# A change to a kernel

A Trainium2 kernel in Tile. Each change is traced through the code before it is run; then its result is given, and at the end why.

## The inputs

From the reference program:

~~~python
D_MODEL = 1024
BATCH = 1
SEQ = 512
DEPTH = 2
GRID_W = 64
CTX_LEN = 256
EPS = 1e-6
F32 = jnp.float32
W_SSM = 256
SSM_GROUP = 16
SSM_GROUPS = W_SSM // SSM_GROUP
SSM_STATE = 64
W_LRU = 256
LRU_BLOCKS = 8
LRU_BLOCK = W_LRU // LRU_BLOCKS
LRU_CONV = 4
LRU_PAD = (2, 1)
LRU_C = 8.0
DA_HEADS = 4
DA_HEAD = 32
DA_VDIM = 2 * DA_HEAD
W_DA = DA_HEADS * DA_VDIM
ROPE_BASE = 10000.0
Q_BLOCK = 128
LAMBDA_INIT_BASE = 0.8
LAMBDA_INIT_AMP = 0.6
LAMBDA_INIT_RATE = 0.3
GLA_HEADS = 4
GLA_DK = 32
GLA_DV = 64
W_GLA = GLA_HEADS * GLA_DV
GLA_RANK = 16
GLA_TAU = 16.0
GLA_CHUNK = 64
N_BRANCH = 4
W_BRANCH = 256
D_FF = 2816
FFN_CONV = 3
FFN_PAD = (1, 1)
IN_TOTAL = sum(s for _, s in IN_LAYOUT)
ALL_PIECES = tuple(n for n, _ in IN_LAYOUT)
CTX_STATE_PIECES = ('ssm_u', 'lru_x', 'da_k', 'da_v', 'gla_k', 'gla_v', 'gla_a')
kernel_name = 'hybrid_gated_s5_rglru_diffattn_gla_dit'
~~~

The reference program's inputs, by name, type and shape:

~~~text
x: float32 [1, 512, 1024]
c: float32 [1, 1024]
ctx: float32 [1, 256, 1024]
c_ctx: float32 [1024]
w_ada: float32 [2, 1024, 6144]
b_ada: float32 [2, 6144]
norm1_g: float32 [2, 1024]
norm2_g: float32 [2, 1024]
w_in: float32 [2, 1024, 6432]
ssm_lam_re: float32 [2, 2, 16, 64]
ssm_lam_im: float32 [2, 2, 16, 64]
ssm_log_step: float32 [2, 2, 16]
ssm_b_re: float32 [2, 2, 16, 64, 16]
ssm_b_im: float32 [2, 2, 16, 64, 16]
ssm_c_re: float32 [2, 2, 16, 16, 64]
ssm_c_im: float32 [2, 2, 16, 16, 64]
ssm_d: float32 [2, 256]
ssm_w_glu: float32 [2, 256, 256]
lru_conv_w: float32 [2, 4, 256]
lru_conv_b: float32 [2, 256]
lru_wr: float32 [2, 2, 8, 32, 32]
lru_br: float32 [2, 2, 256]
lru_wi: float32 [2, 2, 8, 32, 32]
lru_bi: float32 [2, 2, 256]
lru_lam: float32 [2, 2, 256]
da_q_norm: float32 [2, 32]
da_k_norm: float32 [2, 32]
da_lam: float32 [2, 4, 32]
da_out_norm: float32 [2, 64]
gla_wa2: float32 [2, 2, 16, 128]
gla_ba: float32 [2, 2, 128]
gla_out_norm: float32 [2, 64]
w_branch: float32 [2, 4, 256, 1024]
w_out: float32 [2, 1024, 1024]
w_up: float32 [2, 1024, 5632]
ffn_conv_w: float32 [2, 3, 2816]
ffn_conv_b: float32 [2, 2816]
w_down: float32 [2, 2816, 1024]
~~~

## The kernel

This version passes the check below. Parts that the changes do not touch are left out, as marked.

~~~python
import math
from contextlib import ExitStack, nullcontext
import concourse.bass as bass
import concourse.tile as tile
from concourse import mybir
from concourse._compat import with_exitstack
F32 = mybir.dt.float32
F32R = mybir.dt.float32r
I32 = mybir.dt.int32
AF = mybir.ActivationFunctionType
ALU = mybir.AluOpType
AX = mybir.AxisListType
PSUM = bass.MemoryType.PSUM
DRAM = bass.MemoryType.DRAM
P = 128
D = 1024
KT = 8
NLAT = 512
NCTX = 256
T = NLAT + NCTX
DEPTH = 2
DFF = 2816
FT = DFF // P
EPS = 1e-6
LRU_C = 8.0
DA_HEAD = 32
GLA_DK = 32
NCH = T // 8
LN2_HI = 0.693145751953125
LN2_LO = 1.42860676533018e-06
TWO_PI = (6.28125, 0.0019350051879882812, 3.019916e-07)
MAGIC = 12582912.0
MIXER_FIRST = 1000000
PREP_LAST = 2000
DA_AHEAD = 2
EARLY = 6
VEC = (('b_ada', 48), ('norm1', 8), ('norm2', 8), ('ffn_w', 66), ('ffn_b', 22),
       ('lru_cw', 8), ('lru_cb', 2), ('lru_br', 4), ('lru_bi', 4), ('lru_lam', 4),
       ('q_g', 1), ('k_g', 1), ('da_out', 1), ('gla_ba', 2), ('gla_out', 1), ('da_lam', 4),
       ('lam_re', 16), ('lam_im', 16), ('log_step', 16))
VOFF = {}
NV = 0
for _n, _s in VEC:
    VOFF[_n] = (NV, _s)
    NV += _s
ORDER = ('x', 'cT', 'w_ada', 'w_in', 'w_v', 'w_ga', 'w_branch', 'w_out', 'w_up', 'w_down', 'vec',
         's5_b', 's5_c', 's5_d', 'w_glu', 'lru_w', 'gla_wa2', 'consts', 'masks', 'rope', 'cmask')
CONST = (('ident', 128), ('ones', 1), ('bo32', 128), ('bo64', 128), ('eye16', 16), ('sel', 2), ('hm', 4))
COFF = {}
NC = 0
for _n, _s in CONST:
    COFF[_n] = (NC, _s)
    NC += _s
def f32(ap):
    return ap.bitcast(F32)
@with_exitstack
def backbone(ctx, tc, xT, cT, w_ada, w_in, w_v, w_ga, w_branch, w_out, w_up, w_down, vec,
             s5_b, s5_c, s5_d, w_glu, lru_w, gla_wa2, consts, masks, rope, cmask, out, dbg=None):
    nc = tc.nc
    dbg = dbg or {}
    cpool = ctx.enter_context(tc.tile_pool(name="const", bufs=1))
    hp = ctx.enter_context(tc.tile_pool(name="hp", bufs=1))
    wp = ctx.enter_context(tc.tile_pool(name="wp", bufs=3))
    gp_ = ctx.enter_context(tc.tile_pool(name="gp", bufs=25))
    sp = ctx.enter_context(tc.tile_pool(name="sp", bufs=3))
    dp = ctx.enter_context(tc.tile_pool(name="dp", bufs=1, space=DRAM))
    psum = ctx.enter_context(tc.tile_pool(name="psum", bufs=1, space=PSUM))
    def X(name):
        return gp_.tile([P, T], F32, tag="xa", name=name, bufs=8)
    def Y(name, dt=F32):
        return gp_.tile([P, T], dt, tag="y", name=name, bufs=4)
    def Z(name, shape=None, dt=F32):
        return gp_.tile(shape or [P, T], dt, tag="z", name=name, bufs=8)
    def G(name, shape=None, dt=F32):
        return gp_.tile(shape or [P, T], dt, tag="m", name=name, bufs=8)
    def H(name, shape=None, dt=F32):
        return gp_.tile(shape or [P, 512], dt, tag="h", name=name, bufs=6)
    def Q(name, shape=None, dt=F32):
        return gp_.tile(shape or [P, 256], dt, tag="q", name=name, bufs=5)
    def S(name, n, dt=F32, bufs=2):
        return sp.tile([P, n], dt, tag=name, name=name, bufs=bufs)
    def PF(name):
        return psum.tile([P, 512], F32, tag="f", name=name, bufs=3)
    def PS(name):
        return psum.tile([P, 512], F32, tag="s", name=name, bufs=2)
    def P3(name):
        return psum.tile([P, 3, 512], F32, tag="w", name=name, bufs=1)
    def dump(name, ap):
        if name in dbg:
            n = ap.shape[1] if name[1:2] in "hx" or name[0] in "h" else ap.shape[1]
            if "1_" in name and name[0] != "h":
                n = NLAT
            nc.sync.dma_start(dbg[name][:, :n], ap[:, :n])
    c_raw = cpool.tile([P, KT, 2], F32, name="c_raw")
    nc.sync.dma_start(c_raw, cT)
    vt = [cpool.tile([P, NV], F32, name=f"vec{l}") for l in range(DEPTH)]
    for l in range(DEPTH):
        nc.sync.dma_start(vt[l], vec[l])
    cst = cpool.tile([P, NC], F32, name="cst")
    nc.sync.dma_start(cst, consts)
    def C(n):
        o, s = COFF[n]
        return cst[:, o:o + s]
    msk = cpool.tile([P, 2, P], I32, name="msk")
    ident = C('ident')
    epsc = cpool.tile([P, 1], F32, name="epsc")
    nc.vector.memset(epsc, EPS)
    tiny = cpool.tile([P, 1], F32, name="tiny")
    nc.vector.memset(tiny, 1e-30)
    def V(l, name):
        o, n = VOFF[name]
        return vt[l][:, o:o + n]
    cs = cpool.tile([P, KT, 32], F32, name="cs")
    nc.vector.memset(cs, 0.0)
    csig = cpool.tile([P, KT, 2], F32, name="csig")
# ... lines 116 to 118 left out
    for l in range(DEPTH):
        t = cpool.tile([P, 3, 4], F32, name=f"lru_s{l}")
        nc.scalar.activation(t[:, 0, :], V(l, 'lru_lam'), AF.Abs)
        lru_s.append([t[:, i, :] for i in range(3)])
    for l in range(DEPTH):
        nc.scalar.activation(lru_s[l][0], lru_s[l][0], AF.Exp, scale=-1.0)
    for l in range(DEPTH):
        nc.scalar.activation(lru_s[l][0], lru_s[l][0], AF.Ln, bias=1.0)
    for l in range(DEPTH):
        hsc, hbr, hbi = lru_s[l]
        nc.vector.tensor_scalar_min(hbr, V(l, 'lru_lam'), 0.0)
# ... lines 130 to 133 left out
    LAT = (0, NLAT)
    CTX = (NLAT, T)
    last = [None]
    def load_raw(src, nk=KT, cols=P, tag="wraw"):
        t = wp.tile([P, nk, cols], F32, tag=tag, name="wraw", bufs=3)
        last[0] = nc.sync.dma_start(t, src).ins
        return t
    def after():
        return tc.issue_after(last[0])
    def load_split(src, nk=KT, cols=P):
        raw = load_raw(src, nk, cols)
        hi = wp.tile([P, nk, cols], F32R, tag="whi", name="whi", bufs=3)
        lo = wp.tile([P, nk, cols], F32R, tag="wlo", name="wlo", bufs=3)
        nc.scalar.copy(hi, raw)
        nc.vector.tensor_sub(lo, raw, f32(hi))
        return hi, lo
    def split(u, hi, lo, lo_t, hi_t, scale=None, eng=None):
        if scale is None:
            nc.scalar.copy(hi[:, lo_t:hi_t], u[:, lo_t:hi_t])
            nc.vector.tensor_sub(lo[:, lo_t:hi_t], u[:, lo_t:hi_t], f32(hi[:, lo_t:hi_t]))
        else:
            nc.scalar.activation(hi[:, lo_t:hi_t], u[:, lo_t:hi_t], AF.Copy, scale=scale)
            nc.vector.scalar_tensor_tensor(lo[:, lo_t:hi_t], u[:, lo_t:hi_t], scale, f32(hi[:, lo_t:hi_t]),
                                           op0=ALU.mult, op1=ALU.subtract)
    def proj(name, w, act, sg, use, c0=0, cut=None):
        whi, wlo = w
        n = len(act)
        for (a, b) in sg:
            ps = PF(name)
            step = cut or b - a
            for c in range(a, b, step):
                d = c + step
                for k in range(n):
                    hi, lo = act[k]
                    for (wt, x_, st, sp_) in ((whi, hi, k == 0, False), (whi, lo, False, False),
                                              (wlo, hi, False, k == n - 1)):
                        nc.tensor.matmul(ps[:, c - a:d - a], wt[:, k, c0:c0 + P], x_[:, c:d], start=st, stop=sp_)
            use(ps[:, 0:b - a], a, b)
    def proj_all(name, loads, act, parts, use, tail=2):
        n = len(loads)
        ws = {}
        for m in range(n - tail):
            w = load_split(*loads[m])
            proj(name, w, act, parts, lambda ps, a, b: use(m, ps, a, b))
        ws = [load_split(*loads[m]) for m in range(n - tail, n)]
        for pt in parts:
            for i, m in enumerate(range(n - tail, n)):
                proj(name, ws[i], act, [pt], lambda ps, a, b: use(m, ps, a, b))
    def proj_tok(l, which, h, name):
        vt_ = [Z(f"{name}{i}", [P, 3, 256]) for i in range(2)]
        w2 = [load_split(w_v[l, which][:, 4 * i:4 * i + 4, :], nk=4, cols=256) for i in range(2)]
        for tt in range(T // P):
            ps = PF("ps_v" + name)
            for k in range(KT):
                hi, lo = h[k]
                whi, wlo = w2[k // 4]
                for (a, wt, st, sp_) in ((hi, whi, k == 0, False), (lo, whi, False, False), (hi, wlo, False, k == KT - 1)):
                    nc.tensor.matmul(ps[:, 0:256], a[:, tt * P:(tt + 1) * P], wt[:, k % 4, :], start=st, stop=sp_)
            nc.scalar.copy(vt_[tt // 3][:, tt % 3, :], ps[:, 0:256])
        return vt_
    def mmf(name, terms, sg, use):
        for (a, b) in sg:
            ps = PS(name)
            for i, (lhsT, rhs) in enumerate(terms):
                nc.tensor.matmul(ps[:, 0:b - a], lhsT, rhs[:, a:b], start=i == 0, stop=i == len(terms) - 1)
            use(ps[:, 0:b - a], a, b)
    mods = [cpool.tile([P, 48, 2], F32, name=f"mod{l}") for l in range(DEPTH)]
    def ada(l, pairs, first=False):
        mod = mods[l]
        def close(pr, ps, sb, prev):
            if ps is None:
                ps = PF("ps_ac")
            for j in range(2):
                with tc.issue_after(prev) if prev is not None else nullcontext():
                    nc.tensor.matmul(ps[:, 2 * P + 2 * j:2 * P + 2 * j + 2], sb[:, j * P:(j + 1) * P], C('sel'),
                                     start=True, stop=True)
            b0 = pr // KT * 2 * KT + pr % KT
            b = slice(b0, b0 + KT + 1, KT)
            nc.vector.tensor_tensor(mod[:, b, :], ps[:, 2 * P:2 * P + 4].rearrange("p (a b) -> p a b", b=2),
                                    V(l, 'b_ada')[:, b].unsqueeze(2).broadcast_to([P, 2, 2]), op=ALU.add)
        pend = None
        for i, pr in enumerate(pairs):
            ps = PF("ps_ada")
            for j in range(2):
                raw = load_raw(w_ada[l, pr, j], nk=4, cols=2 * P, tag=("wraw", "whi", "wlo")[(2 * i + j) % 3] if first else "wraw")
                for g in range(4):
                    mi = nc.tensor.matmul(ps[32 * g:32 * g + 32, 0:2 * P], cs[:, 4 * j + g, :], raw[:, g, :],
                                          start=j == 0, stop=j == 1, tile_position=(0, 32 * g))
                if j == 0 and first:
                    yield mi.ins
            if first:
                sb = gp_.tile([P, 2 * P], F32, tag="gate", name="adas", bufs=2)
            else:
                sb = S("adas", 2 * P)
            nc.scalar.copy(sb, ps[:, 0:2 * P])
            if first:
                if pend is not None:
                    close(*pend, mi.ins)
                pend = (pr, ps, sb)
                yield mi.ins
            else:
                yield
                close(pr, ps, sb, None)
                yield
        if pend is not None:
            close(*pend, None)
    FIRST = range(KT)
    REST = range(KT, 3 * KT)
    def norm_mod(l, x, g, sh, sc, parts, marks=(None, None)):
        mod = mods[l]
        A = S("modA", 16)
        A3 = A.rearrange("p (k i) -> p k i", i=2)
        for k in range(KT):
            nc.vector.tensor_scalar(A3[:, k, :], mod[:, sc * KT + k, :], 1.0, g[:, k:k + 1], ALU.add, ALU.mult)
        res = []
        for k in range(KT):
            hi = hp.tile([P, T], F32R, tag=f"hh{k}", name="hi")
            lo = hp.tile([P, T], F32R, tag=f"hl{k}", name="lo")
            res.append((hi, lo))
        pn = P3("ps_n")
        acc = None
        for k in range(KT):
            sq = G("sq")
            for (a, b) in parts:
                nc.scalar.activation(sq[:, a:b], x[k][:, a:b], AF.Square)
                if acc is not None:
                    nc.vector.tensor_add(sq[:, a:b], acc[:, a:b], sq[:, a:b])
            acc = sq
            if k == KT - 1:
                warm = S("n_warm", 1)
                nc.scalar.activation(warm, sq[:, 0:1], AF.Sqrt)
        ms, rs, nw = S("n_ms", 6), S("n_rs", 6), S("n_nw", 6)
        pr = {}
        for i, (a, b) in enumerate(parts):
            t0, t1 = a // P, b // P
            pt = pn[:, 0, :] if i == 0 else PS("ps_n")
            for t in range(t0, t1):
                with tc.issue_after(marks[0]) if marks[0] is not None else nullcontext():
                    nc.tensor.matmul(pt[:, t:t + 1], acc[:, t * P:(t + 1) * P], C('ones'), start=True, stop=True)
            mv, rv, nv = ms[:, t0:t1], rs[:, t0:t1], nw[:, t0:t1]
            nc.vector.tensor_scalar(mv, pt[:, t0:t1], 1.0 / D, EPS, ALU.mult, ALU.add)
            nc.scalar.activation(rv, mv, AF.Sqrt)
            nc.vector.reciprocal(rv, rv)
            nc.vector.tensor_mul(nv, rv, rv)
            nc.vector.tensor_mul(nv, nv, mv)
            nc.vector.tensor_scalar(nv, nv, -0.5, 1.5, ALU.mult, ALU.add)
            nc.vector.tensor_mul(rv, rv, nv)
            pb = PS("ps_n") if i else None
            for t in range(t0, t1):
                pr[t] = (pb if i else pn[:, 1 + t // 4, :], (t - t0) % 4 * P)
                with tc.issue_after(marks[1]) if marks[1] is not None else nullcontext():
                    nc.tensor.matmul(pr[t][0][:, pr[t][1]:pr[t][1] + P], rs[:, t:t + 1].broadcast_to([P, P]), ident,
                                     start=True, stop=True)
        for (a, b) in parts:
            cuts = [(max(a, c), min(b, d), i) for i, (c, d) in enumerate((LAT, CTX)) if max(a, c) < min(b, d)]
            for k in range(KT):
                hi, lo = res[k]
                full = G("full")
                for (c, d, i) in cuts:
                    pb, o = pr[c // P]
                    nc.vector.tensor_mul(full[:, c:d], x[k][:, c:d], pb[:, o:o + d - c])
                    nc.scalar.activation(full[:, c:d], full[:, c:d], AF.Identity, scale=A3[:, k, i:i + 1],
                                         bias=mod[:, sh * KT + k, i:i + 1])
                nc.scalar.copy(hi[:, a:b], full[:, a:b])
                nc.vector.tensor_sub(lo[:, a:b], full[:, a:b], f32(hi[:, a:b]))
        return res
    def group_rstd(src, bo, n, sg, name):
        a, b = sg[0][0], sg[-1][1]
        sq = G(name + "sq")
        nc.scalar.activation(sq[:, a:b], src[:, a:b], AF.Square)
        r = G(name + "rs")
        def use(ps, a, b):
            nc.scalar.activation(r[:, a:b], ps, AF.Ln, bias=epsc, scale=1.0 / n)
        mmf(name + "ss", [(bo, sq)], sg, use)
        nc.scalar.activation(r[:, a:b], r[:, a:b], AF.Exp, scale=-0.5)
        return r
# ... lines 310 to 324 left out
    def cmul(o_re, o_im, a_re, a_im, b_re, b_im, t1, t2, neg_im=False):
        tt = nc.vector.tensor_tensor
        tt(t1, a_re, b_re, op=ALU.mult)
        tt(t2, a_im, b_im, op=ALU.mult)
        tt(o_re, t1, t2, op=ALU.subtract)
        tt(t1, a_re, b_im, op=ALU.mult)
        tt(t2, a_im, b_re, op=ALU.mult)
        tt(o_im, t1, t2, op=ALU.add)
    s5w = []
    for l in range(DEPTH):
        s5w.append(dict(
            win=dp.tile([2, 2, P, 8 * P], F32, name=f"s5win{l}"),
            wout=dp.tile([2, 2, P, 8 * P], F32, name=f"s5wout{l}"),
            k=dp.tile([2, P, 240], F32, name=f"s5k{l}"),
            ph=dp.tile([2, 2, P, 8 * NCH], F32, name=f"s5ph{l}"),
            r8=cpool.tile([P, 16], F32, name=f"s5r8{l}")))
    def first():
        return tc.high_priority(offset=MIXER_FIRST)
    def s5_prep(l):
        W = s5w[l]
# ... lines 345 to 367 left out
        pw = sp.tile([P, 2, 9, 16], F32, tag="p_pw", name="p_pw", bufs=1)
# ... lines 369 to 383 left out
        px = sp.tile([P, 2, 2, 16], F32, tag="p_px", name="p_px", bufs=1)
# ... lines 385 to 406 left out
        for d in range(2):
# ... lines 408 to 413 left out
            L = 1
            cur = 0
            while L < NCH:
# ... lines 417 to 422 left out
                if L < NCH:
                    o = 1 - cur
                    s8 = slice(d * 8, d * 8 + 8)
                    cmul(px[:, o, 0, s8], px[:, o, 1, s8], px[:, cur, 0, s8], px[:, cur, 1, s8],
                         px[:, cur, 0, s8], px[:, cur, 1, s8], t1[:, s8], t2[:, s8])
# ... lines 428 to 431 left out
        for hf in range(2):
            kps = []
            for d in range(2):
# ... lines 435 to 446 left out
                for g2 in range(2):
                    q = slice(64 * g2, 64 * g2 + 64)
                    v.tensor_copy(bd[q, :, :, 16 * g2:16 * g2 + 16], bb[q])
                yield
# ... lines 451 to 455 left out
                def pwb(ri, n, rev):
                    t = pw[:, ri, 0:n, o:o + 4]
                    t = t.rearrange("p k g -> p g k")
                    if rev:
                        t = t[:, :, ::-1]
                    return t
                for g in range(4):
                    pr = pwb(0, 9, d == 1)[:, g].unsqueeze(2).broadcast_to([P, 9, 16])
                    pi = pwb(1, 9, d == 1)[:, g].unsqueeze(2).broadcast_to([P, 9, 16])
                    cr = Cp[:, 0, g].unsqueeze(1).broadcast_to([P, 9, 16])
                    ci = Cp[:, 1, g].unsqueeze(1).broadcast_to([P, 9, 16])
                    v.tensor_tensor(clr[:, g], cr, pr, op=ALU.mult)
                    v.tensor_tensor(u1[:, g], ci, pi, op=ALU.mult)
                    v.tensor_tensor(cli[:, g], cr, pi, op=ALU.mult)
                    v.tensor_tensor(u2[:, g], ci, pr, op=ALU.mult)
                    if g % 2:
                        yield
# ... lines 473 to 482 left out
                for g in range(4):
                    for ri, cl in ((0, clr), (1, cli)):
                      with first():
                        nc.tensor.matmul(kp[32 * g:32 * g + 32, 0:P], bd[:, ri, g, :],
                                         cl[:, g, k0:k0 + 8, :].rearrange("p k c -> p (k c)"),
# ... lines 488 to 495 left out
                for ri, bl, sgn in ((0, blr, ALU.subtract), (1, bli, ALU.add)):
                    for g in range(4):
                        pr = pwb(0, 8, d == 0)[:, g].unsqueeze(2).broadcast_to([P, 8, 16])
                        pi = pwb(1, 8, d == 0)[:, g].unsqueeze(2).broadcast_to([P, 8, 16])
                        b0 = bb[:, 0, g].unsqueeze(1).broadcast_to([P, 8, 16])
                        b1 = bb[:, 1, g].unsqueeze(1).broadcast_to([P, 8, 16])
                        v.tensor_tensor(bl[:, g], b0, pr if ri == 0 else pi, op=ALU.mult)
                        v.tensor_tensor(u1[:, g], b1, pi if ri == 0 else pr, op=ALU.mult)
                    v.tensor_tensor(bl, bl, u1, op=sgn)
                    yield
                    pt = P3("ps_bt")[:, 0, :]
                    for g in range(4):
                      with first():
                        nc.tensor.transpose(pt[:, g * P:(g + 1) * P], bl[:, g].rearrange("p k c -> p (k c)"), ident)
                    wt = H("wint")
# ... lines 511 to 519 left out
            mi = v.tensor_add(kt[:, 7, :], f3[:, 0, :], b3[:, 7, :])
            with tc.issue_after(mi.ins):
                v.tensor_tensor(dd, dd, C('eye16'), op=ALU.mult)
            v.tensor_add(kt[:, 7, :], kt[:, 7, :], dd)
            nc.gpsimd.dma_start(W['k'][hf], kt.rearrange("p k c -> p (k c)"))
            yield
    def s5_u(l, h, sg_all):
        ud = dp.tile([2, 8, 16, 8, NCH], F32, name=f"s5u{l}")
        for i in range(2):
            w = load_split(w_in[l, 0 * 2 + i])
            us = Z("us", [P, 8, NCH])
            def use(ps, a, b):
                nc.scalar.copy(us[:, :, a // 8:b // 8], ps.rearrange("p (j s) -> p s j", s=8))
            proj("ps_u", w, h, sg_all, use)
            nc.sync.dma_start(ud[i].rearrange("g c s j -> (g c) (s j)"), us.rearrange("p s j -> p (s j)"))
        return ud
    def s5_mix(l, ud, lat_only):
        W = s5w[l]
        e = NLAT if lat_only else T
        nj = e // 8
        U = [Z(f"U{i}", [P, 8, NCH]) for i in range(2)]
        for i in range(2):
            nc.sync.dma_start(U[i], ud[i].rearrange("g c s j -> (c s) g j"))
        yd = dp.tile([2, 8, 16, 2, 4, NCH], F32, name=f"s5y{l}")
        pieces = [[(slice(1, 33), slice(64, 96)), (slice(33, 96), slice(0, 63))],
                  [(slice(1, 96), slice(95, 0, -1))]]
        outs = [[(slice(0, 64), slice(32, 96)), (slice(64, 96), slice(0, 32))],
                [(slice(0, 96), slice(95, None, -1))]]
        v = nc.vector
        fl = lambda t: t.rearrange("p g n -> p (g n)")
        def pair(name):
            t = G(name, [P, 2, 4, NCH])
            return t, t[:, 0], t[:, 1]
# ... lines 553 to 592 left out
        def readout(hf, hs):
# ... lines 594 to 600 left out
            for g in range(4):
                tt_ = Q("toep", [P, 2, P])
                for g2 in range(2):
                    kv = W['k'][hf, g * 32 + g2 * 16:g * 32 + g2 * 16 + 16, 7 * 16:7 * 16 + P]
                    kv = bass.AP(kv.tensor, kv.offset, [kv.ap[0], (-16, 8), kv.ap[1]])
                    nc.sync.dma_start(tt_[:, g2, :], kv)
                toep.append(tt_)
            py = [PS("ps_y") for _ in range(2)]
            prev = [None, None]
            for g in range(4):
                for g2 in range(2):
                    gi = (hf * 4 + g) * 2 + g2
                    q = slice(64 * g2, 64 * g2 + 64)
                    pv = py[g2][:, g * NCH:(g + 1) * NCH]
                    with (tc.issue_after(prev[g2]) if prev[g2] is not None else nullcontext()):
                        for d in (1, 0):
                            for ri in range(2):
                                nc.tensor.matmul(pv, wo[d * 2 + ri][q, g * P:(g + 1) * P], hs[d][ri][q, g, :],
                                                 start=d == 1 and ri == 0, stop=False)
                        mi = nc.tensor.matmul(pv, toep[g][:, g2, :], U[gi // 8][:, gi % 8, :], start=False, stop=True)
                    prev[g2] = mi.ins
            ysb = G("ysb", [P, 2, 4, NCH])
            for g2 in range(2):
# ... lines 624 to 637 left out
            yf = G("yf", [P, 8, NCH])
            nc.sync.dma_start(yf[:, :, :nj], yd[i].rearrange("t c a g j -> (c a g) t j")[:, :, :nj])
            z = G("s5z")
            nc.scalar.activation(z[:, :e].rearrange("p (j t) -> p t j", t=8), yf[:, :, :nj], AF.Gelu_apprx_tanh)
            zs.append(z)
        wg = H("wglu", [P, 2, 256])
        nc.sync.dma_start(wg, w_glu[l])
        sg = [LAT] if lat_only else [LAT, CTX]
        res = []
        for m in range(2):
            t = G("s5t")
            def use(ps, a, b):
                nc.scalar.activation(t[:, a:b], ps, AF.Tanh, scale=0.5)
            mmf("ps_glu", [(wg[:, k, m * P:(m + 1) * P], zs[k]) for k in range(2)], sg, use)
            v.scalar_tensor_tensor(t[:, :e], t[:, :e], 1.0, zs[m][:, :e], op0=ALU.add, op1=ALU.mult)
            hi, lo = Y("yhi", dt=F32R), Y("ylo", dt=F32R)
            split(t, hi, lo, 0, e, scale=0.5)
            res.append((hi, lo))
            yield
        return res
    def lru_in(l, h, sg_all, sg):
        v = nc.vector
        e = sg[-1][1]
        cw, cb = V(l, 'lru_cw'), V(l, 'lru_cb')
        xcs, gys = [], []
        for i in range(2):
            w = load_split(w_in[l, 2 + i])
            xc = Z("xc")
            def use(ps, a, b):
                nc.scalar.activation(xc[:, a:b], ps, AF.Identity, scale=cw[:, i * 4 + 2:i * 4 + 3], bias=cb[:, i:i + 1])
                for k, off in ((0, -2), (1, -1), (3, 1)):
                    lo_, hi_ = max(a, a - off), min(b, b - off)
                    v.scalar_tensor_tensor(xc[:, lo_:hi_], ps[:, lo_ + off - a:hi_ + off - a],
                                           cw[:, i * 4 + k:i * 4 + k + 1], xc[:, lo_:hi_], op0=ALU.mult, op1=ALU.add)
            proj("ps_lx", w, h, sg_all, use)
            xcs.append(xc)
        for i in range(2):
            w = load_split(w_in[l, 4 + i])
            gy = Z("gy")
            proj("ps_ly", w, h, sg, lambda ps, a, b: nc.scalar.activation(gy[:, a:b], ps, AF.Gelu_apprx_tanh))
            gys.append(gy)
        return xcs, gys
    def lru_mix(l, xcs, gys, lat_only):
        v = nc.vector
        e = NLAT if lat_only else T
        hsc, hbr, hbi = lru_s[l]
        res = []
        for i in range(2):
            hsum = None
            for d in range(2):
                c = d * 2 + i
                wt = sp.tile([P, 2, P], F32, tag="lruw", name="lruw", bufs=2)
                nc.sync.dma_start(wt, lru_w[l, d, i])
                tr, ti, a, th = G("tr"), G("ti"), G("la"), G("lth")
                dst = (tr, ti)
                bb_ = (hbr, hbi)
                for j in range(2):
                    pw_ = PS("ps_ri")
                    nc.tensor.matmul(pw_, wt[:, j, :], xcs[i][:, 0:NLAT], start=True, stop=True)
                    nc.scalar.activation(dst[j][:, 0:NLAT], pw_, AF.Tanh, scale=0.5, bias=bb_[j][:, c:c + 1])
                pw_ = PS("ps_ri")
                for j in range(2):
                    nc.tensor.matmul(pw_[:, j * NCTX:(j + 1) * NCTX], wt[:, j, :], xcs[i][:, NLAT:T], start=True, stop=True)
                for j in range(2):
                    nc.scalar.activation(dst[j][:, NLAT:T], pw_[:, j * NCTX:(j + 1) * NCTX], AF.Tanh, scale=0.5,
                                         bias=bb_[j][:, c:c + 1])
                nc.scalar.activation(th, tr, AF.Tanh, scale=hsc[:, c:c + 1], bias=hsc[:, c:c + 1])
                nc.scalar.activation(a, tr, AF.Exp, scale=hsc[:, c:c + 1], bias=hsc[:, c:c + 1])
                nc.scalar.activation(tr, a, AF.Square)
                v.scalar_tensor_tensor(th, tr, 1.0, th, op0=ALU.add, op1=ALU.mult)
                nc.scalar.activation(th, th, AF.Sqrt, scale=-0.25, bias=tiny)
                v.scalar_tensor_tensor(ti, ti, 1.0, xcs[i], op0=ALU.add, op1=ALU.mult)
                v.tensor_mul(ti, ti, th)
                hh = G("lh")
                if d == 0:
                    v.tensor_tensor_scan(hh[:, NLAT:T], a[:, NLAT:T], ti[:, NLAT:T], 0.0, ALU.mult, ALU.add)
                    v.tensor_tensor_scan(hh[:, 0:NLAT], a[:, 0:NLAT], ti[:, 0:NLAT], hh[:, T - 1:T], ALU.mult, ALU.add)
                    hsum = hh
                else:
                    v.tensor_tensor_scan(hh[:, ::-1], a[:, ::-1], ti[:, ::-1], 0.0, ALU.mult, ALU.add)
                    v.tensor_add(hsum[:, :e], hsum[:, :e], hh[:, :e])
                yield
            v.tensor_mul(hsum[:, :e], hsum[:, :e], gys[i][:, :e])
            hi, lo = Y("yhi", dt=F32R), Y("ylo", dt=F32R)
            split(hsum, hi, lo, 0, e)
            res.append((hi, lo))
            yield
        return res
    def da_qk(l, h, i, sg_all, sg):
        qk = []
        for which, base, s_ in (("q", 6, sg), ("k", 8, sg_all)):
            w = load_split(w_in[l, base + i])
            z = Z("dz" + which)
            proj("ps_" + which, w, h, s_, lambda ps, a, b: nc.scalar.copy(z[:, a:b], ps))
            qk.append(z)
        return qk
    def da_prep(l, i, qk, sg, qgs, rp):
        v = nc.vector
        stk = []
        for which, z, s_, gain in (("q", qk[0], sg, qgs), ("k", qk[1], [LAT, CTX], V(l, 'k_g'))):
# ... lines 738 to 748 left out
            dd = dp.tile([4, 2, 32, T], F32, name=f"dstk{l}{i}{which}")
# ... lines 750 to 753 left out
    def da_stack(stk, hh, sg):
# ... lines 755 to 769 left out
        return res
    def da_mix(l, qks, vt_, lat_only):
        v = nc.vector
        e = NLAT if lat_only else T
        sg = [LAT] if lat_only else [LAT, CTX]
        lam_init = 0.8 - 0.6 * math.exp(-0.3 * l)
        lp = V(l, 'da_lam')
        pr = S("d_pr", 2)
        v.tensor_mul(pr[:32], lp[:32].rearrange("p (a b) -> p a b", b=2)[:, :, 0],
                     lp[:32].rearrange("p (a b) -> p a b", b=2)[:, :, 1])
        pl = PS("ps_lam")
        nc.tensor.matmul(pl[:, 0:2], C('ones')[:32].broadcast_to([32, P]), pr[:32], start=True, stop=True)
        le = S("d_le", 2)
        nc.scalar.copy(le, pl[:, 0:2])
# ... lines 784 to 822 left out
        def values(hd, qt, k0, l2, ps_):
# ... lines 824 to 830 left out
            for (t0, t1) in (((0, 4), (4, 6)) if k0 == 0 else ((4, 6),)):
# ... lines 832 to 836 left out
                for kt in range(t0, t1):
                    wT[kt] = w_[:, (kt - t0) * P:(kt - t0 + 1) * P]
            rows = slice(64 * (hd % 2), 64 * (hd % 2) + 64)
            po = PS("ps_o")
            for kt in range(k0 // P, 6):
# ... lines 842 to 845 left out
        def finish():
            nonlocal o
            if pend[0][1] == 0 and pend[0][0] % 2 == 0:
                o = G("do")
            values(*pend[0])
            if pend[0][1] == e // P - 1 and pend[0][0] % 2 == 1:
                res.append(da_out(l, o, og, e, sg))
            del pend[0]
# ... lines 854 to 863 left out
    def da_out(l, o, og, e, sg):
        r = group_rstd(o, C('bo64'), 64, sg, "do")
        nc.vector.scalar_tensor_tensor(o[:, :e], o[:, :e], og, r[:, :e], op0=ALU.mult, op1=ALU.mult)
        hi, lo = Y("yhi", dt=F32R), Y("ylo", dt=F32R)
        split(o, hi, lo, 0, e)
        return hi, lo
    def gla_in(l, h, sg_all, sg):
        e = sg[-1][1]
        ga = Z("ga")
        w = load_raw(w_ga[l], cols=32)
        for (a, b) in sg_all:
            ps = PF("ps_ga")
            for k in range(KT):
                hi, lo = h[k]
                g = k % 4
                q = slice(32 * g, 32 * g + 32)
                for x_, st, sp_ in ((hi, k < 4, False), (lo, False, k >= 4)):
                    nc.tensor.matmul(ps[q, 0:b - a], w[:, k, :], f32(x_)[:, a:b], start=st, stop=sp_, tile_position=(0, 32 * g))
            nc.scalar.copy(ga[:, a:b], ps[:, 0:b - a])
        w = load_split(w_in[l, 12])
        q = Z("gq")
        proj("ps_gq", w, h, sg, lambda ps, a, b: nc.scalar.activation(q[:, a:b], ps, AF.Copy, scale=GLA_DK ** -0.5))
        w = load_split(w_in[l, 13])
        k = Z("gk")
        proj("ps_gk", w, h, sg_all, lambda ps, a, b: nc.scalar.copy(k[:, a:b], ps))
        vt_ = proj_tok(l, 1, h, "gv")
        sgs = []
        for i in range(2):
            w = load_split(w_in[l, 16 + i])
            t = Z("gsg")
            def use(ps, a, b):
                nc.scalar.activation(t[:, a:b], ps, AF.Tanh, scale=0.5)
                nc.vector.scalar_tensor_tensor(t[:, a:b], t[:, a:b], 1.0, ps, op0=ALU.add, op1=ALU.mult)
            proj("ps_gg", w, h, sg, use)
            sgs.append(t)
        return ga, q, k, vt_, sgs
    def gla_mix(l, ga, q, k, vt_, sgs, lat_only):
        v = nc.vector
        e = NLAT if lat_only else T
        sg = [LAT] if lat_only else [LAT, CTX]
        wa = Q("g_wa", [P, 2, P])
# ... lines 905 to 912 left out
            def use(ps, a, b):
                nc.scalar.activation(t[:, a:b], ps, AF.Abs, bias=ba[:, d:d + 1])
                v.tensor_scalar(m[:, a:b], ps, ba[:, d:d + 1], 0.0, ALU.add, ALU.min)
# ... lines 916 to 965 left out
        def scores(tt):
            As = []
            for d in range(2):
# ... lines 969 to 975 left out
                A = H("gA")
# ... lines 977 to 990 left out
        def values(tt, A, sb_):
            po = PS("ps_go")
            prev = None
            for pr_ in range(2):
                for cc in range(2):
                    oc = pr_ * P + cc * 64
                    c = tt * 2 + cc
                    with (tc.issue_after(prev) if prev is not None else nullcontext()):
                        for d in range(2):
                            nc.tensor.matmul(po[:, oc:oc + 64],
                                             sb_[d][:, cc, 2 * pr_:2 * pr_ + 2, :].rearrange("p h v -> p (h v)"),
                                             dirs[d][0][:, c * 64:c * 64 + 64], start=d == 0, stop=False)
                        for hh in range(2):
                            h = 2 * pr_ + hh
                            mi = nc.tensor.matmul(po[64 * hh:64 * hh + 64, oc:oc + 64],
                                                  vt_[tt // 3][:, tt % 3, 64 * h:64 * h + 64],
                                                  A[:, h * P + cc * 64:h * P + cc * 64 + 64], start=False, stop=True)
                    prev = mi.ins
            for i in range(2):
                nc.scalar.copy(o[i][:, tt * P:(tt + 1) * P], po[:, i * P:(i + 1) * P])
        pend = None
        for tt in range(e // P):
            nxt = scores(tt)
            if pend is not None:
                values(*pend)
            pend = nxt
            yield
        values(*pend)
# ... lines 1019 to 1027 left out
        return res
    def drain(gen):
        while True:
            try:
                next(gen)
            except StopIteration as s:
                return s.value
    def chain(*gens):
        for g in gens:
            yield from g
    def zipgen(main, fill, n):
        for _ in main:
            for _ in range(n):
                next(fill, None)
            yield
    def weave(main, fill, n=1, flush=True):
        val = None
        while True:
            try:
                next(main)
            except StopIteration as st:
                val = st.value
                break
            for _ in range(n):
                next(fill, None)
        if flush:
            for _ in fill:
                pass
        return val
    def gate(l, b, m, h, sg, t):
        w = load_split(w_in[l, 18 + b * 8 + m])
        proj("ps_g", w, h, sg, lambda ps, a, b: nc.scalar.activation(t[:, a:b], ps, AF.Tanh, scale=0.5))
        return t
    def merge_branch(l, b, h, y, acc, sg, first, gates=()):
        v = nc.vector
        wb = None
        for m in range(KT):
# ... lines 1065 to 1068 left out
            else:
                t = gate(l, b, m, h, sg, gp_.tile([P, T], F32, tag="gate", name="gate", bufs=2))
            if first:
                acc.append(X("acc"))
            def use(ps, a, b):
                dst = acc[m] if first else t
                v.scalar_tensor_tensor(dst[:, a:b], t[:, a:b], 1.0, ps, op0=ALU.add, op1=ALU.mult)
                if not first:
                    v.tensor_add(acc[m][:, a:b], acc[m][:, a:b], t[:, a:b])
            proj("ps_p", wb, y, sg, use, c0=(m % 4) * P)
            yield
    def out_proj(l, acc, x, sg, parts):
        e = sg[-1][1]
        hs = []
        for k in range(KT):
            hi = hp.tile([P, T], F32R, tag=f"hh{k}", name="hi")
            lo = hp.tile([P, T], F32R, tag=f"hl{k}", name="lo")
            split(acc[k], hi, lo, 0, e, scale=0.5)
            hs.append((hi, lo))
        def use(m, ps, a, b):
            i = 0 if a < NLAT else 1
            nc.vector.scalar_tensor_tensor(x[m][:, a:b], ps, mods[l][:, 2 * KT + m, i:i + 1], x[m][:, a:b],
                                           op0=ALU.mult, op1=ALU.add)
        proj_all("ps_wo", [(w_out[l, m],) for m in range(KT)], hs, parts, use)
    def ffn(l, h, x, sg, side):
        e = sg[-1][1]
        v = nc.vector
        groups = [(0, 6), (6, 12), (12, 17), (17, 22)]
        cw, cb = V(l, 'ffn_w'), V(l, 'ffn_b')
        for (f0, f1) in groups:
            us = []
            for f in range(f0, f1):
                wg = load_split(w_up[l, f, 1])
                y = Y("fy")
                def use(ps, a, b):
                    n = b - a
                    nc.scalar.activation(y[:, a:b], ps, AF.Identity, scale=cw[:, f * 3 + 1:f * 3 + 2], bias=cb[:, f:f + 1])
                    v.scalar_tensor_tensor(y[:, a + 1:b], ps[:, 0:n - 1], cw[:, f * 3:f * 3 + 1],
                                           y[:, a + 1:b], op0=ALU.mult, op1=ALU.add)
                    v.scalar_tensor_tensor(y[:, a:b - 1], ps[:, 1:n], cw[:, f * 3 + 2:f * 3 + 3],
                                           y[:, a:b - 1], op0=ALU.mult, op1=ALU.add)
                proj("ps_fg", wg, h, sg, use, cut=256 if f == 0 else None)
                nc.scalar.activation(y[:, :e], y[:, :e], AF.Gelu_apprx_tanh)
                wa = load_split(w_up[l, f, 0])
                proj("ps_fa", wa, h, sg, lambda ps, a, b: v.tensor_mul(y[:, a:b], ps, y[:, a:b]))
                hi, lo = Z("uhi", dt=F32R), G("ulo", dt=F32R)
                split(y, hi, lo, 0, e)
                us.append((hi, lo))
                side()
            def use(m, ps, a, b):
                i = 0 if a < NLAT else 1
                v.scalar_tensor_tensor(x[m][:, a:b], ps, mods[l][:, 5 * KT + m, i:i + 1], x[m][:, a:b],
                                       op0=ALU.mult, op1=ALU.add)
            proj_all("ps_fd", [(w_down[l, m][:, f0:f1, :], f1 - f0) for m in range(KT)], us, sg, use,
                     2 if f1 == FT else 0)
    def mixer(gen):
        with tc.high_priority(offset=MIXER_FIRST):
            return drain(gen)
    x = [X(f"x{k}") for k in range(KT)]
    for k in range(KT):
        nc.sync.dma_start(x[k], xT[k])
    nc.sync.dma_start(msk, masks)
    prep = s5_prep(0)
    next(prep)
    marks = list(ada(0, FIRST, True))
    sg_all = [LAT, CTX]
    for l in range(DEPTH):
        lat_only = l == DEPTH - 1
        sg = [LAT] if lat_only else sg_all
        if l == 0:
            h = norm_mod(l, x, V(l, 'norm1'), 0, 1, [(0, T)], (marks[3], marks[5]))
        else:
            with first():
                h = norm_mod(l, x, V(l, 'norm1'), 0, 1, sg_all)
        for k in range(KT):
            dump(f"h{l}_{k}", f32(h[k][0]))
        if l == 0:
            xd = xT
        else:
            xd = dp.tile([KT, P, T], F32, name="x_spill")
            for k in range(KT):
                nc.gpsimd.dma_start(xd[k][:, :NLAT], x[k][:, :NLAT])
        if l == 0:
            with tc.high_priority(offset=-PREP_LAST):
                drain(prep)
        rest = ada(l, REST)
        acc = []
        li = lru_in(l, h, sg_all, sg)
        yl = mixer(lru_mix(l, *li, lat_only))
        ud = s5_u(l, h, sg_all)
        gi = gla_in(l, h, sg_all, sg)
        yg = mixer(gla_mix(l, *gi, lat_only))
        ys = mixer(s5_mix(l, ud, lat_only))
        drain(zipgen(merge_branch(l, 1, h, yl, acc, sg, True), rest, 1))
        qk0 = da_qk(l, h, 0, sg_all, sg)
        dv = proj_tok(l, 0, h, "dv")
        qk1 = da_qk(l, h, 1, sg_all, sg)
        yd_ = mixer(da_mix(l, (qk0, qk1), dv, lat_only))
        drain(zipgen(merge_branch(l, 3, h, yg, acc, sg, False), rest, 1))
        drain(zipgen(merge_branch(l, 0, h, ys, acc, sg, False), rest, 1))
        early = [gate(l, 2, m, h, sg, H("gate")) for m in range(EARLY if lat_only else 0)]
        drain(zipgen(merge_branch(l, 2, h, yd_, acc, sg, False, early), rest, 1))
        drain(rest)
        for nm, yy in (("yb", yl), ("yd", yg), ("yc", yd_), ("ya", ys)):
            for i in range(2):
                dump(f"{nm}{l}_{i}", f32(yy[i][0]))
        e = sg[-1][1]
        x = [X(f"x{k}") for k in range(KT)]
        with after():
            for k in range(KT):
                nc.sync.dma_start(x[k][:, :e], xd[k][:, :e])
        parts = [(0, 256), (256, NLAT)] if lat_only else sg_all
        out_proj(l, acc, x, sg, parts)
        for k in range(KT):
            dump(f"xm{l}_{k}", x[k])
        with first():
            h = norm_mod(l, x, V(l, 'norm2'), 3, 4, parts)
        if l + 1 < DEPTH:
            nxt = ada(l + 1, FIRST)
            side = lambda: next(nxt, None)
            with tc.high_priority(offset=-PREP_LAST):
                drain(s5_prep(l + 1))
        else:
            side = lambda: None
        ffn(l, h, x, sg, side)
        for k in range(KT):
            dump(f"xo{l}_{k}", x[k])
    for k in range(KT):
        nc.sync.dma_start(out[k], x[k][:, :NLAT])
OUT_SHAPE = (KT, P, NLAT)
def constants():
    import numpy as np
    f = np.float32
    c = {}
    c['ident'] = np.eye(P, dtype=f)
    c['ones'] = np.ones((P, 1), f)
    i = np.arange(P)
    c['bo32'] = (i[:, None] // 32 == i[None] // 32).astype(f)
    c['bo64'] = (i[:, None] // 64 == i[None] // 64).astype(f)
    row = np.repeat(np.arange(NLAT // 64), 64).astype(f)
    col = np.tile(np.arange(64), NLAT // 64).astype(f)
    inv = (1.0 / (10000.0 ** (np.arange(0, 16, 2, dtype=f) / f(16)))).astype(f)
    dd = i % 32
    ang = np.where((dd < 16)[:, None], row[None] * inv[dd % 8][:, None], col[None] * inv[dd % 8][:, None]).astype(f)
    cosn = np.cos(ang).astype(f)
    sinn = (np.sin(ang) * np.where(dd % 16 < 8, -1.0, 1.0)[:, None]).astype(f)
    t = np.arange(T)
    cm = np.broadcast_to((t % 64 != 0).astype(f), (P, T))
    c['eye16'] = (i[:, None] % 16 == np.arange(16)[None]).astype(f)
    c['sel'] = (i[:, None] % 32 == np.arange(2)[None]).astype(f)
    c['hm'] = (i[:, None] // 32 == np.arange(4)[None]).astype(f)
    cc = np.concatenate([c[n] for n, _ in CONST], axis=1)
    j, q = i[:, None], i[None]
    same = j // 64 == q // 64
    m = np.stack([same & (j <= q), same & (j >= q)], axis=1).astype(np.int32)
    return cc, m, np.stack([cosn, sinn]), cm
def pack(inp):
    import numpy as np
    g = {k: np.asarray(v) for k, v in inp.items()}
    L = DEPTH
    A = {}
    tok = np.concatenate([g['x'][0], g['ctx'][0]], axis=0)
    A['xT'] = tok.T.reshape(KT, P, T)
    A['cT'] = np.stack([g['c'][0], g['c_ctx']], axis=-1).reshape(KT, P, 2).transpose(1, 0, 2)
    def blk(w, cols=P):
        _, K, Cc = w.shape
        return w.reshape(L, K // P, P, Cc // cols, cols).transpose(0, 3, 2, 1, 4)
    A['w_ada'] = g['w_ada'].reshape(L, 2, 4, P, 3, 2, KT, P).transpose(0, 4, 6, 1, 3, 2, 5, 7).reshape(L, 24, 2, P, 4, 2 * P)
    wi = g['w_in']
    f = np.arange(256).reshape(2, 8, 16)
    py = f.reshape(2, 4, 2, 16).transpose(0, 3, 2, 1).reshape(-1)
    A['w_in'] = blk(np.concatenate([wi[:, :, :2304], wi[:, :, 2336:]], axis=2))
    A['w_v'] = np.stack([blk(wi[:, :, 1280:1536], 256)[:, 0], blk(wi[:, :, 1792:2048], 256)[:, 0]], axis=1)
    A['w_ga'] = blk(wi[:, :, 2304:2336], 32)[:, 0]
    wb = g['w_branch'].copy()
    wb[:, 0] = wb[:, 0][:, py]
    A['w_branch'] = wb.reshape(L, 4, 2, P, 2, 512).transpose(0, 1, 4, 3, 2, 5)
    A['w_out'] = blk(g['w_out'])
    A['w_up'] = g['w_up'].reshape(L, KT, P, 2, FT, P).transpose(0, 4, 3, 2, 1, 5)
    A['w_down'] = blk(g['w_down'])
    def fm(v):
        return v.reshape(L, -1, P).transpose(0, 2, 1)
    def rep(v):
        return np.tile(v, (1, P // v.shape[1]))[:, :, None]
    def s5v(v):
        return v.reshape(L, 2, 8, P).transpose(0, 3, 1, 2).reshape(L, P, 16)
    lam4 = np.zeros((L, P, 4), np.float32)
    lam4[:, :32] = g['da_lam'].transpose(0, 2, 1)
    parts = {
        'b_ada': fm(g['b_ada']), 'norm1': fm(g['norm1_g']), 'norm2': fm(g['norm2_g']),
        'ffn_w': g['ffn_conv_w'].transpose(0, 2, 1).reshape(L, FT, P, 3).transpose(0, 2, 1, 3).reshape(L, P, 66),
        'ffn_b': fm(g['ffn_conv_b']),
        'lru_cw': g['lru_conv_w'].transpose(0, 2, 1).reshape(L, 2, P, 4).transpose(0, 2, 1, 3).reshape(L, P, 8),
        'lru_cb': fm(g['lru_conv_b']), 'lru_br': fm(g['lru_br'].reshape(L, -1)),
        'lru_bi': fm(g['lru_bi'].reshape(L, -1)), 'lru_lam': fm(g['lru_lam'].reshape(L, -1)),
        'q_g': rep(g['da_q_norm']), 'k_g': rep(g['da_k_norm']), 'da_out': rep(g['da_out_norm']),
        'gla_ba': g['gla_ba'].transpose(0, 2, 1), 'gla_out': rep(g['gla_out_norm']), 'da_lam': lam4,
# ... lines 1266 to 1269 left out
    def s5m(re, im):
        z = np.stack([re, im], axis=2)
        z = z.reshape(L, 2, 2, 2, 4, 2, 64, 16)
        return z.transpose(0, 1, 3, 5, 6, 2, 4, 7).reshape(L, 2, 2, P, 2, 4, 16)
    A['s5_b'] = s5m(g['ssm_b_re'], g['ssm_b_im'])
    A['s5_c'] = s5m(g['ssm_c_re'].transpose(0, 1, 2, 4, 3), g['ssm_c_im'].transpose(0, 1, 2, 4, 3))
    d = g['ssm_d'].reshape(L, 8, 2, 1, 16)
    A['s5_d'] = np.broadcast_to(d, (L, 8, 2, 16, 16)).reshape(L, 2, P, 16).transpose(0, 2, 1, 3)
    A['w_glu'] = g['ssm_w_glu'][:, py][:, :, py].reshape(L, 2, P, 256).transpose(0, 2, 1, 3)
    lw = np.zeros((L, 2, 2, P, 2, P), np.float32)
    for t, nm in enumerate(('lru_wr', 'lru_wi')):
# ... lines 1281 to 1283 left out
    A['lru_w'] = lw
    wa = np.zeros((L, 32, 2, P), np.float32)
    for dd in range(2):
        wa[:, 16 * dd:16 * dd + 16, dd] = g['gla_wa2'][:, dd]
    A['gla_wa2'] = np.tile(wa, (1, 4, 1, 1))
    A['consts'], A['masks'], A['rope'], A['cmask'] = constants()
    return {k: np.ascontiguousarray(v) for k, v in A.items()}
def kernel(**inputs):
# ... lines 1292 to 1299 left out
    for name, a in packed.items():
        arrays[f"in_{name}_dram"] = a
        args.append(nc.dram_tensor(f"in_{name}_dram", a.shape, _mybir.dt.from_np(a.dtype), kind="ExternalInput").ap())
    o = nc.dram_tensor("out_0_dram", OUT_SHAPE, F32, kind="ExternalOutput").ap()
    with _tile.TileContext(nc, schedule_with_timeline_sim=True) as tc:
        backbone(tc, *args, o)
    r = _run(nc, [arrays], core_ids=[0])
    got = r.results[0]["out_0_dram"]
    return _np.ascontiguousarray(got.reshape(D, NLAT).T).reshape(1, NLAT, D)
~~~

## The check

Each version is built for the chip and then run in the instruction-level simulator with its race detector on. The run must end, and the outputs must be finite and agree with the reference within bounds. A version can fail by a data race, a semaphore race, a deadlock, NaN or inf, wrong values, a read of memory that it has not written, or a refusal by the build. The simulator fills memory that was never written with NaN and refuses most reads of bytes that still belong to an earlier tile. Tile gives a tile its slot at its first write; tiles of one tag take their slots in the order in which the code first writes them, while other ready work may be reordered; a deadlock over slots is found when the kernel is built.

## Change 1, to the kernel above

~~~diff
--- before.py
+++ after.py
@@ -34,10 +34,14 @@
 PREP_LAST = 2000
 DA_AHEAD = 2
 EARLY = 6
+FILL1 = 2
+FILL2 = 1
 VEC = (('b_ada', 48), ('norm1', 8), ('norm2', 8), ('ffn_w', 66), ('ffn_b', 22),
        ('lru_cw', 8), ('lru_cb', 2), ('lru_br', 4), ('lru_bi', 4), ('lru_lam', 4),
        ('q_g', 1), ('k_g', 1), ('da_out', 1), ('gla_ba', 2), ('gla_out', 1), ('da_lam', 4),
        ('lam_re', 16), ('lam_im', 16), ('log_step', 16))
+PAIRS = ([(k, KT + k) for k in range(KT)] + [(2 * KT + k, 2 * KT + k + 1) for k in range(0, KT, 2)]
+         + [(3 * KT + k, 4 * KT + k) for k in range(KT)] + [(5 * KT + k, 5 * KT + k + 1) for k in range(0, KT, 2)])
 VOFF = {}
 NV = 0
 for _n, _s in VEC:
@@ -207,8 +211,8 @@
                 with tc.issue_after(prev) if prev is not None else nullcontext():
                     nc.tensor.matmul(ps[:, 2 * P + 2 * j:2 * P + 2 * j + 2], sb[:, j * P:(j + 1) * P], C('sel'),
                                      start=True, stop=True)
-            b0 = pr // KT * 2 * KT + pr % KT
-            b = slice(b0, b0 + KT + 1, KT)
+            b0, b1 = PAIRS[pr]
+            b = slice(b0, b1 + 1, b1 - b0)
             nc.vector.tensor_tensor(mod[:, b, :], ps[:, 2 * P:2 * P + 4].rearrange("p (a b) -> p a b", b=2),
                                     V(l, 'b_ada')[:, b].unsqueeze(2).broadcast_to([P, 2, 2]), op=ALU.add)
         pend = None
@@ -238,7 +242,8 @@
         if pend is not None:
             close(*pend, None)
     FIRST = range(KT)
-    REST = range(KT, 3 * KT)
+    REST = range(KT, 20)
+    LAST = range(20, 24)
     def norm_mod(l, x, g, sh, sc, parts, marks=(None, None)):
         mod = mods[l]
         A = S("modA", 16)
@@ -1153,6 +1158,9 @@
                 drain(prep)
         rest = ada(l, REST)
         acc = []
+        if l > 0:
+            for _ in range(FILL1):
+                next(rest)
         li = lru_in(l, h, sg_all, sg)
         yl = mixer(lru_mix(l, *li, lat_only))
         ud = s5_u(l, h, sg_all)
@@ -1183,14 +1191,14 @@
             dump(f"xm{l}_{k}", x[k])
         with first():
             h = norm_mod(l, x, V(l, 'norm2'), 3, 4, parts)
+        nxt = chain(ada(l, LAST), *([ada(l + 1, FIRST)] if l + 1 < DEPTH else []))
+        for _ in range(FILL2):
+            next(nxt)
         if l + 1 < DEPTH:
-            nxt = ada(l + 1, FIRST)
-            side = lambda: next(nxt, None)
             with tc.high_priority(offset=-PREP_LAST):
                 drain(s5_prep(l + 1))
-        else:
-            side = lambda: None
-        ffn(l, h, x, sg, side)
+        ffn(l, h, x, sg, lambda: next(nxt, None))
+        drain(nxt)
         for k in range(KT):
             dump(f"xo{l}_{k}", x[k])
     for k in range(KT):
@@ -1233,7 +1241,8 @@
     def blk(w, cols=P):
         _, K, Cc = w.shape
         return w.reshape(L, K // P, P, Cc // cols, cols).transpose(0, 3, 2, 1, 4)
-    A['w_ada'] = g['w_ada'].reshape(L, 2, 4, P, 3, 2, KT, P).transpose(0, 4, 6, 1, 3, 2, 5, 7).reshape(L, 24, 2, P, 4, 2 * P)
+    wa = g['w_ada'].reshape(L, 2, 4, P, 6 * KT, P)[:, :, :, :, np.array(PAIRS).reshape(-1)].reshape(L, 2, 4, P, 24, 2, P)
+    A['w_ada'] = wa.transpose(0, 4, 1, 3, 2, 5, 6).reshape(L, 24, 2, P, 4, 2 * P)
     wi = g['w_in']
     f = np.arange(256).reshape(2, 8, 16)
     py = f.reshape(2, 4, 2, 16).transpose(0, 3, 2, 1).reshape(-1)
~~~

### Trace

1. The hunks, in order.
 - Constants: `FILL1 = 2`, `FILL2 = 1`, and `PAIRS`, 24 tuples naming which two of the 48 modulation columns each `w_ada` pair holds.
 - `ada.close`: `b0, b1 = PAIRS[pr]`, then `slice(b0, b1 + 1, b1 - b0)`. It touches `mod` columns, `b_ada` columns and the PF tile.
 - `REST` becomes `range(KT, 20)`, and `LAST = range(20, 24)` is new.
 - Main loop, `l > 0`: two `next(rest)` before `lru_in`. Tags are wraw, f and adas.
 - After norm2: `nxt = chain(ada(l, LAST), ...)`, one `next(nxt)`, `ffn` with a side lambda on `nxt`, then `drain(nxt)`.
 - `pack`: `w_ada` is re-gathered by `PAIRS`.

2. `PAIRS` by index.
 - pr 0..7: (k, 8+k).
 - pr 8..11: (16,17), (18,19), (20,21), (22,23).
 - pr 12..19: (24+k, 32+k).
 - pr 20..23: (40,41), (42,43), (44,45), (46,47).
 The count is 8+4+8+4 = 24, and each of 0..47 appears once. `KT` is defined above `PAIRS` in the printed head, so the name exists.

3. Is the new slice right? For pr=0, `slice(0, 9, 8)` gives 0 and 8. For pr=8, `slice(16, 18, 1)` gives 16 and 17. For pr=19, `slice(31, 40, 8)` gives 31 and 39. For pr=23, `slice(46, 48, 1)` gives 46 and 47. Each selects two columns, so `mod[:, b, :]` is [P, 2, 2], as is the PSUM view `"p (a b) -> p a b"` with b=2. The `b_ada` view uses the same `b`. Its broadcast to [P, 2, 2] holds.

4. Does `pack` agree with that order? The reshape gives (L, 2, 4, P, 48, P). Indexing axis 4 by the flattened 48-entry list keeps the shape, and splitting gives (L, 2, 4, P, 24, 2, P). `transpose(0, 4, 1, 3, 2, 5, 6)` gives (L, 24, 2, P, 4, 2, P), and the final reshape gives (L, 24, 2, P, 4, 256). That is the shape that `load_raw(w_ada[l, pr, j], nk=4, cols=2 * P)` takes: P, 4, 256. The two 128-wide halves are the columns `PAIRS[pr]` in order, matching `close` with j = 0, 1. The later `wa = np.zeros(...)` rebinds the name after this use, which is harmless.

5. Who reads `mods`, and which pairs supply it?
 - norm1 reads 0..15: FIRST.
 - `out_proj` reads `2 * KT + m`, 16..23: pr 8..11, in REST.
 - norm2, called with 3 and 4, reads 24..39: pr 12..19, in REST.
 - `ffn` reads `mods[l][:, 5 * KT + m, i:i + 1]`, 40..47: pr 20..23, now only in LAST.
 `drain(rest)` stands before `out_proj` and norm2, so REST is complete in program order before those reads. The `ffn` read remains to be counted.

6. Count of yields in `ada` with `first=False`. One pair runs the matmuls and `nc.scalar.copy(sb, ps[:, 0:2 * P])`, then `yield`, then `close(pr, ps, sb, None)`, then `yield`. So odd-numbered `next` calls do the matmuls of a pair, and even-numbered calls do its `close`, which is the only write into `mod`. For LAST:
 - call 1: matmuls of pr 20; call 2: write 40, 41;
 - call 3: matmuls of pr 21; call 4: write 42, 43;
 - call 5: matmuls of pr 22; call 6: write 44, 45;
 - call 7: matmuls of pr 23; call 8: write 46, 47.
 Eight calls are needed.

7. How many calls come before the first `ffn` read of these columns? `for _ in range(FILL2): next(nxt)` with FILL2 = 1 makes call 1. Inside `ffn`, `groups = [(0, 6), (6, 12), (12, 17), (17, 22)]`, and `side()` runs once at the end of each f. For the first group f = 0, 1, 2, 3, 4, 5 make calls 2, 3, 4, 5, 6, 7. Then `proj_all("ps_fd", ...)` is traced for the group, with tail 0 because f1 = 6 is not `FT` = 22. Only seven calls have been made. Call 8 falls at the end of f = 6 in the second group.

8. What does the first group's `proj_all` read? Its loop runs m = 0..7, each calling `use(m, ps, a, b)` with `v.scalar_tensor_tensor(x[m][:, a:b], ps, mods[l][:, 5 * KT + m, i:i + 1], ...)`. For m = 0..5 the columns 40..45 were written by calls 2, 4 and 6. For m = 6 the column is 46, and for m = 7 it is 47. Neither has been written.

9. Could another write supply 46 and 47? `mods` are allocated as `cpool.tile([P, 48, 2], F32, name=f"mod{l}")` with no memset in the printed lines. The only printed writer is the `tensor_tensor` in `close`. For layer 0, FIRST and REST wrote 0..39, and nothing earlier touched 46 or 47. Layer 1 has its own tile `mod1`.

10. Could the scheduler move the write ahead of the read? `close` for pr 23 is traced after the reading instruction on the same columns, so Tile records a write-after-read dependency and the write follows the read. Priorities reorder only ready work. The read therefore finds unwritten bytes on every schedule. With the simulator's NaN fill, the scale operand for `x[6]` and `x[7]` is unwritten, and the sums there would become NaN if the run went on.

11. The previous order, for contrast: REST was `range(KT, 3 * KT)` and was drained before `ffn`, so all gate columns existed. The split is what moves pr 23 one call too late; layer 1 has the same count, 1 + 6 = 7.

12. Remaining places.
 - Slots: the `next(nxt)` before `ffn` leaves one PF tile and one `adas` tile live until f = 0's `side()`. PF has 3 slots, and the `proj` tiles of f = 0 rotate through the other two, each released by its `use`. No cycle appears there.
 - FILL1 makes two calls, so pr 8 is matmulled and closed at once and nothing is left held.
 - `rest`: 12 pairs give 24 yields, of which layer 1 spends two early; `next(fill, None)` in `zipgen` tolerates exhaustion.
 - `nxt` in layer 0: 8 + 16 = 24 yields against 1 + 22 = 23 calls. `drain(nxt)` then finishes before layer 1's norm1, so columns 0..15 of `mod1` are written in time. In layer 1, `chain` holds LAST alone.

13. Weighing. Layout, slices and slot use hold. The one fault is certain: in layer 0's first `ffn` group, `mods[0]` columns 46 and 47 are read before any instruction writes them. NaN in `x[6]` and `x[7]` would be its consequence, so the unwritten read is met first. The forecast is a failure by a read of never-written memory, with NaN as the next likeliest label.

Verdict before the run: it reads memory that it has not written, or goes out of bounds (chance of passing: 3 in 100).

### Result

The version read memory that it had not written, or went out of bounds.

~~~text
RuntimeError: Attempt to read data for sbuf tensor mod0_111 (id: 17) accessed memory that's uninitialized
~~~

## Trying a fix

Steps 6 to 8 found this fault. The message names `mod0_111`, which is `mods[0]`; with `FILL2 = 1` only seven calls precede the first group's `proj_all`, so columns 46 and 47 are unwritten. A repair can supply the eighth call; `FILL2 = 2` does so for both layers.

~~~diff
--- before.py
+++ after.py
@@ -36,5 +36,5 @@
 EARLY = 6
 FILL1 = 2
-FILL2 = 1
+FILL2 = 2
 VEC = (('b_ada', 48), ('norm1', 8), ('norm2', 8), ('ffn_w', 66), ('ffn_b', 22),
        ('lru_cw', 8), ('lru_cb', 2), ('lru_br', 4), ('lru_bi', 4), ('lru_lam', 4),
~~~

Two calls before `ffn` and six `side()` calls at f = 0 to 5 make eight, so the `close` of pr 23 is traced before the first `proj_all` in each layer. Pair 20 is now closed at once, leaving no PF or `adas` tile pending there. Layer 0 spends 2 + 22 = 24 calls on 24 yields, which completes columns 0 to 15 of `mod1`. A slot cycle or another hidden fault remains possible but unlikely. Chance of passing: 93 in 100.

The patched version passed the check.

The run confirms that eight calls before the first group's `proj_all` suffice; the patched version was not run on a chip. The patch cures the fault: pr 23's `close` is now traced before its readers in both layers. It keeps the split of `LAST` and gives up only tracing pr 20's `close` inside `ffn`. An added `next(nxt, None)` before `proj_all` in `ffn` would be another place for the eighth call (not run).

## Why change 1 failed

The deciding rule is Tile's dependency tracking: a write traced after a read of the same bytes is ordered behind that read, so it cannot supply it. Before the change these lines were protected by `REST = range(KT, 3 * KT)` with `drain(rest)` ahead of `ffn`.

On a chip the same read would come before the write, so the first group's terms added to x[6] and x[7] would be scaled by whatever bytes the tile held (inferred, not run).

The trace in hindsight. Step 7 decided it, with steps 6 and 8, and all three hold. The result settles step 9's doubt, that no unprinted write fills the tile, and step 13's ranking of the unwritten read before NaN. Step 12's slot check fits the result: a deadlock over slots is found when the kernel is built, and the failing version got past the build to the read. The patched version passed, so no second fault that the check finds was hidden behind the first.

To carry over. When work that fills a tile is moved into a generator advanced as a side task, compare, for each read of the tile, the `next` calls needed to trace the write of the bytes it reads with the calls made before that read is traced. Where a loop reads all of the columns that such work fills with no call in between, as the first group's `proj_all` does with 40 to 47, the last write of them must be traced before that loop.
